# A change to a kernel

A Trainium2 kernel in raw Bass. Each change is traced through the code before it is run; then its result is given, and at the end why.

## The inputs

From the reference program:

~~~python
D_MODEL = 1024
BATCH = 1
SEQ = 512
DEPTH = 1
DEC_BATCH = 1
DEC_SEQ = 1024
PAST_LEN = 128
GRID_W = 64
N_ATTN_HEADS = 8
HEAD_DIM = 64
ATTN_WIDTH = N_ATTN_HEADS * HEAD_DIM
WIN_ROWS_MAX = 8
WIN_COLS = 16
CONV_WIDTH = D_MODEL - ATTN_WIDTH
CONV_GROUPS = 8
CONV_K = 31
IN_COLS = 3 * ATTN_WIDTH + 2 * CONV_WIDTH
N_EXPERTS = 16
EC_FACTOR = 2
D_EXPERT = 2816
N_MOD = 6
EPS = 1e-6
kernel_name = "hymba_na_conformer_ec_encoder"
_drawn_inputs = setup_inputs
def setup_inputs(seed: int = 0) -> dict:
    key = jax.random.key(seed)
    ks = jax.random.split(key, 24)
    f32 = jnp.float32
    nrm = lambda k, shape, s: (jax.random.normal(k, shape, f32) * s).astype(f32)
    return {
        "x_prompt": nrm(ks[0], (BATCH, SEQ, D_MODEL), 1.0),
        "x_sample": nrm(ks[1], (DEC_BATCH, DEC_SEQ, D_MODEL), 1.0),
        "c_prompt": nrm(ks[2], (BATCH, D_MODEL), 1.0),
        "c_sample": nrm(ks[3], (DEC_BATCH, D_MODEL), 1.0),
        "ada_w": nrm(ks[4], (D_MODEL, N_MOD * D_MODEL), 0.5 * D_MODEL ** -0.5),
        "ada_b": nrm(ks[5], (N_MOD * D_MODEL,), 0.01),
        "norm1_g": 1.0 + nrm(ks[6], (D_MODEL,), 0.01),
        "w_in": nrm(ks[7], (D_MODEL, IN_COLS), D_MODEL ** -0.5),
        "q_norm_g": 1.0 + nrm(ks[8], (HEAD_DIM,), 0.01),
        "k_norm_g": 1.0 + nrm(ks[9], (HEAD_DIM,), 0.01),
        "rpb": nrm(ks[10], (N_ATTN_HEADS, 2 * WIN_ROWS_MAX - 1, 2 * WIN_COLS - 1), 0.1),
        "conv_w": nrm(ks[11], (CONV_K, CONV_WIDTH), CONV_K ** -0.5),
        "conv_b": nrm(ks[12], (CONV_WIDTH,), 0.01),
        "conv_ln_g": 1.0 + nrm(ks[13], (CONV_WIDTH,), 0.01),
        "conv_ln_b": nrm(ks[14], (CONV_WIDTH,), 0.01),
        "w_out": nrm(ks[15], (D_MODEL, D_MODEL), D_MODEL ** -0.5),
        "norm2_g": 1.0 + nrm(ks[16], (D_MODEL,), 0.01),
        "w_router": nrm(ks[17], (D_MODEL, N_EXPERTS), D_MODEL ** -0.5),
        "w_gate": nrm(ks[18], (N_EXPERTS, D_MODEL, D_EXPERT), D_MODEL ** -0.5),
        "w_up": nrm(ks[19], (N_EXPERTS, D_MODEL, D_EXPERT), D_MODEL ** -0.5),
        "w_down": nrm(ks[20], (N_EXPERTS, D_EXPERT, D_MODEL), D_EXPERT ** -0.5),
    }
def setup_inputs(seed=0):
    import zlib
    import numpy as np
    out = dict(_drawn_inputs(seed))
    spreads = {}
    factors = {'ada_b': 6.957,
     'norm1_g': 8.0,
     'q_norm_g': 8.0,
     'k_norm_g': 8.0,
     'rpb': 8.0,
     'conv_b': 8.0,
     'conv_ln_g': 8.0,
     'conv_ln_b': 29.766,
     'norm2_g': 8.0}
    for name, (base, spread) in spreads.items():
        noise = np.random.default_rng([zlib.crc32(name.encode()), seed]).standard_normal(out[name].shape)
        drawn = base * np.exp(spread * noise) if base else spread * noise
        out[name] = jnp.asarray(drawn.astype(out[name].dtype))
    for name, factor in factors.items():
        out[name] = (out[name] * factor).astype(out[name].dtype)
    return out
~~~

## The kernel

This version passes the check below. Parts that the changes do not touch are left out, as marked.

~~~python
import itertools
from contextlib import ExitStack
import numpy as np
import concourse.bass as bass
from concourse import mybir
F32 = mybir.dt.float32
F32R = mybir.dt.float32r
U32 = mybir.dt.uint32
ALU = mybir.AluOpType
ACT = mybir.ActivationFunctionType
AX = mybir.AxisListType
P = 128
D = 1024
KD = D // P
PROMPT, SAMPLE = 512, 1024
TOKENS = PROMPT + SAMPLE
TILES = TOKENS // P
NCH = TOKENS // 512
MODS = 6
HEADS, DH = 8, 64
WA = HEADS * DH
WC = D - WA
IN_COLS = 3 * WA + 2 * WC
GRID_W, WIN_ROWS, WIN_COLS = 64, 8, 16
# ... lines 25 to 34 left out
Q_COLS, K_COLS = 16, 32
COL_BLOCKS = GRID_W // Q_COLS
KEY_COL0 = [min(max(Q_COLS * j - WIN_COLS // 2, 0), GRID_W - K_COLS) for j in range(COL_BLOCKS)]
ROW_SETS = [(0, 0, 0, 8, 8, 0), (PROMPT, 0, 0, 12, 16, 256), (PROMPT, 8, 4, 12, 16, 640)]
PATTERN = [0, 1, 1, 2]
BIAS_COLS = 1024
# ... lines 41 to 51 left out
MIX_ORDER = list(range(PROMPT // P, TILES)) + list(range(PROMPT // P))
# ... lines 53 to 64 left out
def program(nc, A, outs):
# ... lines 66 to 88 left out
    with g:
        ident = sb(g, "ident", [P, P])
        ones64 = sb(g, "ones64", [P, P])
        eps_col = sb(g, "eps_col", [P, 1])
# ... lines 93 to 108 left out
        store_counts = front(nc, A, sem, sb, ps, ada_d, rows_of, x_d, qk_d, conv_d, v_d, vw_d,
              ident, ones64, eps_col, vecs, convp, qkg, modv, modq, a1, a2, bias_p, bias_s, qk0, v)
        affT = sb(g, "affT", [80, SAMPLE // 2])
        o_ctx = ExitStack()
        with o_ctx:
# ... lines 114 to 134 left out
            mix(nc, A, sem, sb, ps, rows_of, x_d, y_d, conv_d, xhat_d, ident, eps_col, modv, a2, affT, attn,
                conv, wo, mh, ml, gate1, wr, w_raw, xt, h2, small, affP, vals, idxu)
        experts(nc, A, sem, sb, ps, y_d, ada_d, xhat_d, ident, vecs, modq, affT, vals, idxu)
Z_TILES = [("gate", 0), ("value", 0), ("gate", 1), ("value", 1), ("q", 0), ("k", 0), ("v", 0),
           ("gate", 2), ("value", 2), ("q", 1), ("k", 1), ("gate", 3), ("value", 3), ("v", 1), ("q", 2), ("k", 2),
           ("v", 2), ("q", 3), ("k", 3), ("v", 3)]
MOD_TURN = {3: 5, 4: 6}
MOD_COUNT = {3: 14, 4: 16}
AHEAD_MODS = 2
PAIRS_K = KD // 2
H_ORDER = ([(0, 0), (1, 0), (2, 0), (3, 0), (0, 1), (1, 1), (2, 1), (3, 1), (0, 2), (1, 2), (2, 2), (3, 2)] +
           [(k, n) for k in range(4, KD) for n in range(NCH)])
Z_COL0 = {"q": 0, "k": WA, "v": 2 * WA, "value": 3 * WA, "gate": 3 * WA + WC}
NZ = len(Z_TILES)
TAPS_STEP = 8
TAPS_PART = (3, 3, 2)
CONV_V = CONV_K - 1
CONV_DONE = [2 + (CONV_V * (j + 1) - 1) // TAPS_STEP for j in range(4)]
FIRST_TAP = {2 + CONV_V * j // TAPS_STEP: j for j in range(4)}
LN_STEP = [done + 1 for done in CONV_DONE]
def side_jobs():
    jobs = {s: [] for s in range(NZ + 3)}
    for i, (kind, j) in enumerate(Z_TILES):
        if kind in "qkv":
            jobs[i + 1] += [("turn" if kind == "v" else "ss", i, n) for n in range(NCH)]
    for j in range(4):
        m = LN_STEP[j]
        jobs[m] += [("mean", j, n) for n in range(NCH)]
        jobs[m + 1] += [("var", j, n) for n in range(NCH)]
    return jobs
def in_parts(jobs, s):
    per = -(-len(jobs[s]) // NCH)
    if s == NZ - 1:
        return [jobs[s][:1], jobs[s][1:], []]
    return [jobs[s][per * n:per * (n + 1)] for n in range(NCH)]
def front(nc, A, sem, sb, ps, ada_d, rows_of, x_d, qk_d, conv_d, v_d, vw_d,
          ident, ones64, eps_col, vecs, convp, qkg, modv, modq, a1, a2, bias_p, bias_s, qk0, v):
# ... lines 172 to 175 left out
    HALVES = 2 * MODS
# ... lines 177 to 192 left out
    z_act, z_dve = sem("z_out_act"), sem("z_out_dve")
    side_done, side_act = sem("side_done"), sem("side_out_act")
    pads_set, conv_taps = sem("pads_set"), sem("conv_taps")
    ln_cent, ln_sq, ln_r, ln_norm, ln_out = sem("ln_centred"), sem("ln_square"), sem("ln_rstd"), sem("ln_normed"), sem("ln_out")
# ... lines 197 to 199 left out
    LAST = NZ - 1
# ... lines 201 to 215 left out
    with ExitStack() as c:
# ... lines 217 to 231 left out
        psS = ps(c, "psS", [P, 2, 512])
# ... lines 233 to 236 left out
        cent64 = sb(c, "cent64", [P, P])
        def view(at, *dims):
# ... lines 239 to 241 left out
            flat_view = shared[:, at:at + size]
# ... lines 243 to 250 left out
        sqz, zg = view(0, 2, TOKENS), view(2 * TOKENS, 2, TOKENS)
        rr, lnr = view(4 * TOKENS, TOKENS), view(5 * TOKENS, TOKENS)
        at = 6 * TOKENS
        u1, acc1, sg, u0, acc0 = (view(at, UW), view(at + UW, AW), view(at + UW + AW, TOKENS),
                                  view(at + UW + AW + TOKENS, UW), view(at + 2 * UW + AW + TOKENS, AW))
        u, acc = (u0, u1), (acc0, acc1)
        U_P, U_S = 0, PROMPT + 2 * PAD
        A_P, A_S = 0, PROMPT + 2 * PAD
# ... lines 259 to 263 left out
        HALF_K = KD // 2
# ... lines 265 to 270 left out
        def x_turned_at(half):
            return psZ[:, 2 + 3 * half, :].rearrange("p (k q) -> p k q", q=P)
        def x_pairs_at(half):
            return psZ[:, 2 + 3 * half, :].rearrange("p (k a b) -> p k b a", a=P // 2, b=2)
        def kept_at(half, t):
            at = xhT[:, HALF_K * half:HALF_K * (half + 1), chunk(t // 4)].rearrange("p k (b a) -> p k b a", b=2)
            return at[:, :, :, t % 4 * (P // 2):(t % 4 + 1) * (P // 2)]
        def pair_turned_at(q):
            return psS[:, q % 2, 256:256 + P].rearrange("p (g r) -> p r g", r=P // CG)
        def rows_at(m):
            return psS[:, m % 2, 0:GC]
        def turned_at(m, grp):
            return psS[:, m % 2, 256:512].rearrange("p (b g r) -> p g b r", g=CG, r=P // CG)[:, :, :, grp]
# ... lines 284 to 291 left out
        def split_hi(act, ct):
# ... lines 293 to 295 left out
            act.activation(w_hi[:, ct % 2], w_raw[:, ct % WR], ACT.Copy).then_inc(w_hi_ready, 1)
# ... lines 297 to 300 left out
        def chunk(n):
            return slice(n * 512, (n + 1) * 512)
        def parts(store):
            return 2 if store[1] == "conv" else 2 * COL_BLOCKS if store[1] == "v" and Z_TILES[store[2]][1] < 2 else 1
        def conv_cols(n):
            at = A_P if n == 0 else A_S + (n - 1) * 512
            return slice(at, at + 512)
        def by_block(ap):
            return ap.rearrange("p (r j c) -> p j r c", j=COL_BLOCKS, c=Q_COLS)
        with nc.Block() as block:
# ... lines 311 to 314 left out
            def _(sp):
# ... lines 316 to 322 left out
                def load_aw(i):
                    sp.wait_ge(ada_half, i - PAIRS_K + 1 if i < PAIRS_K + HALF_SLOTS else i - HALF_SLOTS + 1)
                    m, half = divmod(i, 2)
                    sp.dma_start(aw[half_slot(i)], aw_v[:, 4 * half:4 * half + 4, m * D:(m + 1) * D]).then_inc(
# ... lines 327 to 362 left out
                for s in range(NZ + 3):
# ... lines 364 to 377 left out
                    while n < len(stores) and stores[n][0] == s:
# ... lines 379 to 383 left out
                        elif what == "v":
                            sp.wait_ge(v_out, NCH * (Z_TILES[i][1] + 1))
                            if Z_TILES[i][1] < 2:
                                for j in range(COL_BLOCKS):
                                    for row in range(2):
                                        store_v_window(sp, vw_d, zg[:, i % 2, :], j, row, Z_TILES[i][1], stored[n % 3])
# ... lines 390 to 392 left out
                        else:
                            sp.wait_ge(ln_out, i + 1)
                            sp.dma_start(conv_d[i, :, 0:PROMPT], acc[i % 2][:, A_P:A_P + PROMPT]).then_inc(stored[n % 3], 16)
                            sp.dma_start(conv_d[i, :, PROMPT:TOKENS], acc[i % 2][:, A_S:A_S + SAMPLE]).then_inc(stored[n % 3], 16)
                        n += 1
                    if s == LN_STEP[2] + 2:
# ... lines 399 to 405 left out
                        for h in range(2):
                            sp.dma_start(bias_p[:, h], A["bias"][h][:, :, 0:ROW_SETS[1][5]]).then_inc(bias_first, 16)
                            sp.dma_start(bias_s[:, h], A["bias"][h][:, :, ROW_SETS[1][5]:BIAS_COLS]).then_inc(bias_first, 16)
# ... lines 409 to 417 left out
            def _(pe):
                done = [0]
                def fill(bank, count):
                    for _ in range(count):
                        pe.matmul(bank[:, 0:P], ident[:, :], ident[:, :], start=True, stop=True)
                def turn_x(t):
                    pe.wait_ge(xn_ready, t + 1)
                    for half, kept in enumerate((xT_act, xT_dve)):
                        if t >= 1:
                            pe.wait_ge(kept, t)
                        for k in range(HALF_K):
                            at = (HALF_K * half + k) * P
                            mm = pe.transpose(x_turned_at(half)[:, k, :], xt[:, t, at:at + P], ident[:, :])
                        mm.then_inc(xT_done, 1)
                def ada_pair(q):
# ... lines 433 to 435 left out
                    for k in range(KD):
                        for g in range(CG):
                            mm = pe.matmul(psS[32 * g:32 * g + 32, q % 2, 0:P], cs[:, k, :],
                                           aw_pair[q][:, k, g * P:(g + 1) * P], start=(k == 0), stop=(k == KD - 1))
                    mm.then_inc(ada_half, 1)
                def turn_pair(q):
                    pe.wait_ge(ada_row, q + 1)
                    pe.transpose(psS[:, q % 2, 256:256 + P], ada_sb[:, q % 2, 0:P], ident[:, :]).then_inc(ada_turned, 1)
                def ada(i):
                    m, half = divmod(i, 2)
                    wait_half(pe, i)
                    if half == 0:
# ... lines 448 to 452 left out
                            pe.wait_ge(mod_ready, MOD_COUNT[m - 2])
                    for k in range(4):
                        for g in range(CG):
                            mm = pe.matmul(psS[32 * g:32 * g + 32, m % 2, 0:GC], cs[:, 4 * half + k, :],
                                           aw[half_slot(i)][:, k, g * GC:(g + 1) * GC], start=(half == 0 and k == 0),
                                           stop=(half == 1 and k == 3))
                    mm.then_inc(ada_half, 1)
                def turn_mod(m):
                    pe.wait_ge(ada_row, m + 1 + ROWS)
                    for b in range(2):
                        mm = pe.transpose(psS[:, m % 2, 256 + b * P:256 + (b + 1) * P], ada_sb[:, m % 2, b * P:(b + 1) * P], ident[:, :])
                    mm.then_inc(ada_turned, 1)
                def z_part(s, n, k):
                    bank = psZ[:, 3 * (s % 2) + n, :]
                    pe.matmul(bank, w_hi[:, s % 2, k, :], paired(h_hi[:, k, chunk(n)]), start=(k == 0), stop=False)
                    pe.matmul(bank, w_hi[:, s % 2, k, :], paired(h_lo[:, k, chunk(n)]), start=False, stop=False)
                    return pe.matmul(bank, w_lo[:, s % 2, k, :], paired(h_hi[:, k, chunk(n)]), start=False, stop=(k == KD - 1))
                def side(job):
                    i = index[job]
                    if i >= 2:
                        was, wj, wn = flat[i - 2][1]
                        if was in ("var", "ss"):
                            pe.wait_ge(side_act, sum(s_act[:i - 1]))
                        elif was == "mean":
                            pe.wait_ge(ln_cent, NCH * wj + wn + 1)
                        else:
                            pe.wait_ge(v_out, NCH * Z_TILES[wj][1] + wn + 1)
                    else:
                        pe.wait_ge(consts, CONSTS)
                        pe.wait_ge(ada_row, MODS + ROWS)
                        pe.wait_ge(mod_ready, MOD_COUNT[4])
                    kind, j, n = job
                    bank = psS[:, i % 2, :]
                    if kind == "mean":
                        pe.wait_ge(conv_taps, CONV_V * (j + 1))
                        mm = pe.matmul(bank, cent64[:, :], acc[j % 2][:, conv_cols(n)], start=True, stop=True)
                    elif kind == "var":
                        pe.wait_ge(ln_sq, NCH * j + n + 1)
                        mm = pe.matmul(bank, ones64[:, :], lnr[:, chunk(n)], start=True, stop=True)
                    elif kind == "ss":
                        pe.wait_ge(z_act, sum(acts[:j + 1]))
                        mm = pe.matmul(bank, ones64[:, :], sqz[:, j % 2, chunk(n)], start=True, stop=True)
                    else:
                        pe.wait_ge(z_act, sum(acts[:j + 1]) + (n if j == LAST else 0))
                        for b in range(4):
                            mm = pe.transpose(bank[:, b * P:(b + 1) * P],
                                              sqz[:, j % 2, (4 * n + b) * P:(4 * n + b + 1) * P], ident[:, :])
                    mm.then_inc(side_done, 1)
                    assert i == done[0]
                    done[0] += 1
                def both(k, n):
                    pe.wait_ge(h_lo_ready, H_ORDER.index((k, n)) + 1)
                    for s in range(2):
                        if k == 0 and n == 0:
                            pe.wait_ge(w_lo_ready, s + 1)
                        z_part(s, n, k)
                pe.wait_ge(c_loaded, 48)
                turn_x(0)
                turn_x(1)
# ... lines 512 to 587 left out
            def _(act):
# ... lines 589 to 591 left out
                act.dma_start(ones64[:, :], A["ones64"]).then_inc(consts, 16)
                act.dma_start(convp[:, :, :], A["conv_pack"]).then_inc(consts, 16)
                act.dma_start(cent64[:, :], A["cent64"]).then_inc(consts, 16)
# ... lines 595 to 598 left out
                def square_x(t):
# ... lines 600 to 603 left out
                    act.activation(st[:, 1, t:t + 1], st[:, 0, t:t + 1], ACT.Ln, bias=eps_col[:, :],
# ... lines 605 to 607 left out
                def keep_turned(t):
                    act.wait_ge(xT_done, 2 * t + 1)
                    act.activation(kept_at(0, t), x_pairs_at(0), ACT.Copy).then_inc(xT_act, 1)
                def modulate(k, n):
                    grp, cols = min(n, 1), chunk(n)
# ... lines 613 to 616 left out
                    act.activation(h_hi[:, k, cols], xhT[:, k, cols], ACT.Identity, bias=modv[:, grp, 0, k:k + 1],
# ... lines 618 to 655 left out
                def evacuate(s):
# ... lines 657 to 664 left out
                    elif kind in "qk":
                        act.activation(sqz[:, s % 2, :], prods, ACT.Square)
                        wait_row(act, s)
                        if kind == "q":
                            act.wait_ge(ada_row, 1)
                            for n in range(NCH):
                                m = act.activation(zg[:, s % 2, chunk(n)].rearrange("p (j r c) -> p j r c", j=COL_BLOCKS, c=Q_COLS),
# ... lines 672 to 675 left out
                    elif kind == "v" and s == LAST:
                        for n in range(NCH):
                            act.wait_ge(z_done, NZ + n)
                            act.activation(sqz[:, s % 2, chunk(n)], psZ[:, 3 * (s % 2) + n, :], ACT.Copy).then_inc(z_act, 1)
                    elif kind == "v":
                        act.activation(sqz[:, s % 2, :], prods, ACT.Copy).then_inc(z_act, 1)
                for s in range(NZ + 3):
# ... lines 683 to 685 left out
                    if s in FIRST_TAP:
                        j = FIRST_TAP[s]
                        act.wait_ge(z_dve, gated_by(j))
                        if j >= 2:
                            wait_store(act, "conv", j - 2)
                        act.activation(acc[j % 2], u[j % 2][:, 0:AW], ACT.Identity, bias=convp[:, j, CONV_K:CONV_K + 1],
                                       scale=convp[:, j, 0:1]).then_inc(first_taps, 1)
                    for job in jobs[s]:
                        kind, j, n = job
                        i = index[job]
                        if kind == "ss":
                            before = sum(1 for k, _ in Z_TILES[:j] if k in "qk")
                            if before:
                                act.wait_ge(qk_out, NCH * (before - 1) + n + 1)
                        if kind in ("var", "ss"):
                            act.wait_ge(side_done, i + 1)
                            row = lnr if kind == "var" else rr
                            act.activation(row[:, chunk(n)], psS[:, i % 2, :], ACT.Ln, bias=eps_col[:, :]).then_inc(side_act, 1)
                        if kind == "mean":
                            act.wait_ge(side_done, i + 1)
                            act.activation(acc[j % 2][:, conv_cols(n)], psS[:, i % 2, :], ACT.Copy).then_inc(ln_cent, 1)
                        if kind == "turn":
                            act.wait_ge(side_done, i + 1)
                            if n == 0:
                                wait_row(act, j)
                            act.activation(zg[:, j % 2, chunk(n)], psS[:, i % 2, :], ACT.Copy).then_inc(v_out, 1)
                    if s < NZ and early:
                        evacuate(s)
                    for job in jobs[s]:
                        kind, j, n = job
                        if kind in ("var", "ss"):
                            act.wait_ge(side_act, sum(s_act[:index[job] + 1]))
                            row, counter = (lnr, ln_r) if kind == "var" else (rr, qk_r)
                            act.activation(row[:, chunk(n)], row[:, chunk(n)], ACT.Exp, scale=-0.5).then_inc(counter, 1)
                    for job in jobs[s]:
                        kind, j, n = job
                        if kind == "mean":
                            act.wait_ge(ln_cent, NCH * j + n + 1)
                            if j >= 1:
                                act.wait_ge(ln_norm, NCH * j)
                            act.activation(lnr[:, chunk(n)], acc[j % 2][:, conv_cols(n)], ACT.Square).then_inc(ln_sq, 1)
                    for j in range(4):
                        if s == LN_STEP[j] + 1:
                            act.wait_ge(ln_norm, NCH * (j + 1))
                            act.activation(acc[j % 2], acc[j % 2], ACT.Silu, bias=convp[:, j, CONV_K + 2:CONV_K + 3],
# ... lines 731 to 734 left out
            def _(pool):
                pool.memset(eps_col[:, :], EPS).then_inc(const_set, 1)
# ... lines 737 to 739 left out
                for at in (U_P, U_P + PAD + PROMPT, U_S, U_S + PAD + SAMPLE):
                    m = pool.memset(u0[:, at:at + PAD], 0.0)
                m.then_inc(pads_set, 1)
                pool.wait_ge(ada_half, HALVES)
                for at in (U_P, U_P + PAD + PROMPT, U_S, U_S + PAD + SAMPLE):
                    m = pool.memset(u1[:, at:at + PAD], 0.0)
                m.then_inc(pads_set, 1)
            def tap(dve, j, t):
                src, dst = u[j % 2][:, t:t + AW], acc[j % 2]
# ... lines 749 to 755 left out
            def _(dve):
                taps = 0
                def pair_rows(q):
# ... lines 759 to 761 left out
                    dve.tensor_tensor(ada_sb[:, q % 2, 0:P], psS[:, q % 2, 0:P], pair_bias[:, q * P:(q + 1) * P],
                                      ALU.add).then_inc(ada_row, 1)
                def pair_mods(q):
                    dve.wait_ge(ada_turned, q + 1)
                    turned, ks = pair_turned_at(q), slice(2 * q, 2 * q + 2)
# ... lines 767 to 789 left out
                def mod_squares(m):
# ... lines 791 to 795 left out
                    for grp in range(2):
                        if m == 3:
                            last = dve.tensor_copy(modq[:, grp, 0, :], mod_sq[:, :, grp])
                        else:
                            last = dve.scalar_tensor_tensor(out=modq[:, grp, 1, :], in0=mod_sq[:, :, grp], scalar=1.0,
                                                            in1=vecs[:, 2 * KD:3 * KD], op0=ALU.add, op1=ALU.mult)
                    last.then_inc(modq_steps, 1)
# ... lines 803 to 809 left out
                def low_part(k, n):
                    i, grp, cols = H_ORDER.index((k, n)) + 1, min(n, 1), chunk(n)
                    dve.wait_ge(h_hi_ready, i)
                    dve.tensor_scalar(xhT[:, k, cols], xhT[:, k, cols], a1[:, grp, k:k + 1], modv[:, grp, 0, k:k + 1],
                                      ALU.mult, ALU.add).then_inc(hm_ready, 1)
                    dve.wait_ge(hm_ready, i)
                    dve.tensor_tensor(h_lo[:, k, cols], xhT[:, k, cols], h_hi[:, k, cols].bitcast(F32),
# ... lines 817 to 823 left out
                dve.tensor_scalar(qkg[:, 0:1], qkg[:, 0:1], DH ** -0.5, None, ALU.mult)
# ... lines 825 to 864 left out
                for s in range(1, NZ + 3):
# ... lines 866 to 885 left out
                    for job in jobs[s]:
                        kind, j, n = job
                        if kind == "var":
                            dve.wait_ge(ln_r, NCH * j + n + 1)
                            dve.tensor_tensor(acc[j % 2][:, conv_cols(n)], acc[j % 2][:, conv_cols(n)], lnr[:, chunk(n)],
                                              ALU.mult).then_inc(ln_norm, 1)
                        elif kind == "ss":
                            before = sum(1 for k, _ in Z_TILES[:j] if k in "qk")
                            dve.wait_ge(qk_r, NCH * before + n + 1)
                            out, r = zg[:, j % 2, chunk(n)], rr[:, chunk(n)]
# ... lines 896 to 914 left out
def store_v_window(sp, vw_d, tile, j, row, at, stored):
    first = row * GRID_W + KEY_COL0[j]
    sp.dma_start(vw_d[j].rearrange("(t r c) d -> c r t d", r=2, c=K_COLS)[:, row, :, at * P:(at + 1) * P],
# ... lines 918 to 921 left out
def load_v(sp, v, v_d, j, n0, n1, half, loaded):
    v_rows = v_d.rearrange("(n r c) d -> r c n d", r=4, c=GRID_W)
    cols = slice(half * (WA // 2), (half + 1) * (WA // 2))
    for r in range(4):
        sp.dma_start(v[r * K_COLS:(r + 1) * K_COLS, :, :].rearrange("p (n j) d -> p n j d", j=COL_BLOCKS)[:, n0:n1, j, cols],
                     v_rows[r, KEY_COL0[j]:KEY_COL0[j] + K_COLS, n0:n1, cols]).then_inc(loaded, 16)
def attend(nc, A, sem, sb, ps, store_counts, qk_d, v_d, vw_d, ada_d, conv_d, ident, attn, bias_p, bias_s, qk0, v, conv, wo, mh, ml, gate1, wr, w_raw):
# ... lines 929 to 943 left out
    FIRST = slice(MIX_ORDER[0] * P, (MIX_ORDER[0] + 1) * P)
    with ExitStack() as c:
# ... lines 946 to 956 left out
        bias = sb(c, "bias", [P, 4, 3, BIAS_COLS])
        psS = ps(c, "psSc", [P, 4, 512])
# ... lines 959 to 964 left out
        def bias_of(h, s, j):
            at, w = ROW_SETS[s][5], ROW_SETS[s][3] * K_COLS
            if h >= 2:
                return bias[:, (h - 2) % 4, PATTERN[j], at:at + w]
            if s == 0:
                return bias_p[:, h, PATTERN[j], :]
            at -= ROW_SETS[1][5]
            return bias_s[:, h, PATTERN[j], at:at + w]
        with nc.Block() as block:
            @block.sync
            def _(sp):
                def heads(t, cols, loaded):
                    if t >= 2:
                        sp.wait_ge(s_done, 2 * NB * (t - 1))
                    for w in range(2):
                        sp.dma_start(qk[t % 2][:, w, cols], qk_d[4 * w + t][:, cols]).then_inc(loaded, 16)
                def biases(h):
                    if h >= 6:
                        sp.wait_ge(s_biased, 2 * NB * 2)
                    sp.dma_start(bias[:, (h - 2) % 4], A["bias"][h]).then_inc(bias_loaded[(h - 2) % 4], 16)
# ... lines 985 to 988 left out
                heads(1, slice(0, TOKENS), qk_loaded[1])
# ... lines 990 to 994 left out
                for t in (2, 3):
                    heads(t, slice(0, TOKENS), qk_loaded[t])
# ... lines 997 to 1006 left out
            def _(pe):
                def scores(i):
                    h, b, s, j = unit(i)
                    t0, qr, kr, rows, _, _ = ROW_SETS[s]
# ... lines 1011 to 1014 left out
                    lo = DH * (h % 2)
                    at = t0 + qr * GRID_W + j * P
                    q = qk[h // 2 % 2][lo:lo + DH, 0, at:at + P]
                    k = qk[h // 2 % 2][lo:lo + DH, 1, t0 + kr * GRID_W:t0 + (kr + rows) * GRID_W].rearrange(
                        "p (r c) -> p r c", c=GRID_W)[:, :, KEY_COL0[j]:KEY_COL0[j] + K_COLS]
                    pe.matmul(psS[:, i % 4, 0:rows * K_COLS], q, k, start=True, stop=True).then_inc(s_done, 1)
# ... lines 1021 to 1027 left out
                def fill(bank, count):
                    for _ in range(count):
                        pe.matmul(bank[:, 0:P], ident[:, :], ident[:, :], start=True, stop=True)
                def pv(u):
                    h, b, s, j = unit(2 * u)
                    t0, qr, kr, rows, _, _ = ROW_SETS[s]
# ... lines 1034 to 1043 left out
                    for m in range(rows // 4):
                        for w in range(2):
                            mm = pe.matmul(psO[w * DH:(w + 1) * DH, u % 2, 0:P],
                                           v[:, (first + m) * COL_BLOCKS + j, (h + w) * DH:(h + w + 1) * DH], pT[:, u % 2, m, w, :],
                                           start=(m == 0), stop=(m == rows // 4 - 1))
# ... lines 1049 to 1061 left out
            def _(dve):
                for u in range(PAIRS + 4):
                    if u < PAIRS:
# ... lines 1065 to 1071 left out
                        for i in (2 * u, 2 * u + 1):
# ... lines 1073 to 1075 left out
                            dve.tensor_tensor_reduce(out=sc[:, i % 2, 0:w], in0=psS[:, i % 4, 0:w],
# ... lines 1077 to 1108 left out
            def _(act):
                def keep_turned(o):
# ... lines 1111 to 1114 left out
                    act.activation(pT[:, o % 2, 0:n, :, :].rearrange("p m w q -> p w m q"),
                                   psT[:, :, 0:n * P].rearrange("p w (m q) -> p w m q", q=P), ACT.Copy).then_inc(pT_out, 1)
                def w_hi(k):
                    act.wait_ge(w_loaded[k], 32)
                    act.activation(wo[:, k, 0, :], w_raw[:, k, :], ACT.Copy).then_inc(w_hi_ready, 1)
                for u in range(PAIRS + 2):
                    if u == PAIRS - 3:
                        act.wait_ge(conv_loaded, 16)
                        act.activation(mh[:, 0, 4:8], conv[:, 0, :, 0:P], ACT.Copy).then_inc(m_hi, 1)
                    if u == PAIRS:
                        act.wait_ge(o_out, PAIRS - COL_BLOCKS)
                        act.activation(mh[:, 0, 0:4], attn[:, :, FIRST], ACT.Copy).then_inc(m_hi, 1)
# ... lines 1127 to 1129 left out
                    if u < PAIRS:
                        w = ROW_SETS[unit(2 * u)[2]][3] * K_COLS
                        for i in (2 * u, 2 * u + 1):
# ... lines 1133 to 1137 left out
                            act.activation(pr[:, i % PR, 0:w], sc[:, i % 2, 0:w], ACT.Exp, bias=nm[:, i % 4:i % 4 + 1], scale=-1.0,
# ... lines 1139 to 1144 left out
def square_cols(row):
    return row.rearrange("p (q b i) -> p b q i", q=P // 32, i=32)
def top_op(dve, vals, idxu, affT, n, top_v, top_i, top_d):
    r, op = divmod(n, TOP_OPS)
    sl8 = slice(8 * r, 8 * r + 8)
# ... lines 1150 to 1159 left out
def mix(nc, A, sem, sb, ps, rows_of, x_d, y_d, conv_d, xhat_d, ident, eps_col, modv, a2, affT, attn,
# ... lines 1161 to 1177 left out
    with ExitStack() as c:
# ... lines 1179 to 1184 left out
        LAST = TILES - 1
        HALVES = (slice(0, D // 2), slice(D // 2, D))
# ... lines 1187 to 1194 left out
        with nc.Block() as block:
# ... lines 1196 to 1302 left out
            def _(act):
                def split(t):
# ... lines 1305 to 1308 left out
                    at = MIX_ORDER[t] * P
                    act.activation(mh[:, t % 2, 0:4], attn[:, :, at:at + P], ACT.Copy)
                    act.activation(mh[:, t % 2, 4:8], conv[:, t // 4, :, t % 4 * P:(t % 4 + 1) * P], ACT.Copy).then_inc(m_hi, 1)
                act.preload_act_table_set("natural_log_exp_and_others")
                for k in range(3, KD):
                    act.wait_ge(w_loaded[k], 32)
                    act.activation(w_hi[:, k, :], w_raw[:, k, :], ACT.Copy).then_inc(w_hi_ready, 1)
                def parts_out(t):
                    act.wait_ge(logit_done, 2 * t + 1)
                    act.activation(part, psL[:, 0, 256:256 + P], ACT.Copy).then_inc(part_out, 1)
                for s in range(TILES + 2):
                    if s >= 2:
                        parts_out(s - 2)
                    if s == TILES:
# ... lines 1323 to 1327 left out
                        act.activation(st[:, 1, LAST:LAST + 1], st[:, 0, LAST:LAST + 1], ACT.Ln, bias=st[:, 2, 1:2],
# ... lines 1329 to 1334 left out
                        act.activation(xh[:, LAST % 2, HALVES[1]], xt[:, LAST % XR, HALVES[1]], ACT.Copy,
                                       scale=st[:, 3, LAST:LAST + 1]).then_inc(xh_last, 1)
                    elif 1 <= s < TILES:
# ... lines 1338 to 1342 left out
                        act.activation(st[:, 1, t:t + 1], st[:, 0, t:t + 1], ACT.Ln, bias=eps_col[:, :],
# ... lines 1344 to 1346 left out
                    if s >= 2:
# ... lines 1348 to 1351 left out
                        act.activation(ex[:, t % 2, :], psL[:, 0, 0:EXPERTS], ACT.Exp, bias=lg[:, 1, t % 2:t % 2 + 1],
# ... lines 1353 to 1355 left out
                    if 1 <= s < TILES + 1:
# ... lines 1357 to 1360 left out
                        for k in range(KD if t < LAST else HALF_TURNS):
                            m = act.activation(h2[:, t % 2, k, :], psT[:, k // 4, (k % 4) * P:(k % 4 + 1) * P], ACT.Identity,
                                               bias=modv[:, group(MIX_ORDER[t]), 2, k:k + 1],
                                               scale=a2[:, group(MIX_ORDER[t]), k:k + 1])
                        m.then_inc(h2_ready, 1)
                    if s == LAST:
# ... lines 1367 to 1370 left out
                        act.activation(st[:, 2, 1:2], st[:, 2, 0:1], ACT.Identity, bias=eps_col[:, :], scale=1.0 / D).then_inc(ln_done, 1)
            @block.vector
            def _(dve):
                def split(t):
                    at = MIX_ORDER[t] * P
                    dve.wait_ge(m_hi, t + 2)
                    dve.tensor_tensor(ml[:, t % 2, 0:4], attn[:, :, at:at + P], mh[:, t % 2, 0:4].bitcast(F32),
# ... lines 1378 to 1389 left out
                def logits_back(t):
# ... lines 1391 to 1393 left out
                    at = 32 * routed_set(MIX_ORDER[t])
                    if t >= 2:
                        dve.wait_ge(aff_t, t - 1)
                    dve.tensor_scalar(af[:, t % 2, at:at + EXPERTS], ex[:, t % 2, :], lg[:, 3, t % 2:t % 2 + 1], None,
                                      ALU.mult).then_inc(aff_ready, 1)
                def keep_affinities(t):
                    at, cols = 32 * routed_set(MIX_ORDER[t]), slice((t % 4) * P, (t % 4 + 1) * P)
                    dve.wait_ge(aff_t, t + 1)
                    out = affT[at:at + EXPERTS, cols] if at or t == LAST else affP[:, cols]
                    dve.tensor_copy(out, psL[at:at + EXPERTS, 1, 0:P]).then_inc(aff_out, 1)
# ... lines 1404 to 1418 left out
                for s in range(1, TILES + 2):
# ... lines 1420 to 1438 left out
                    if s < TILES + 1:
                        t = s - 1
                        cols = slice(0, D) if t < LAST else HALVES[0]
# ... lines 1442 to 1445 left out
                        dve.tensor_scalar(xh[:, t % 2, cols], xt[:, t % XR, cols], st[:, 3, t:t + 1], None, ALU.mult).then_inc(xh_ready, 1)
# ... lines 1447 to 1467 left out
def experts(nc, A, sem, sb, ps, y_d, ada_d, xhat_d, ident, vecs, modq, affT, vals, idxu):
    RING_GU, RING_DN = 3, 3
    HS, DS = 4, 3
    AHEAD, BEHIND = 2, 2
# ... lines 1472 to 1482 left out
    gu_done, dn_done = sem("gate_up_done"), sem("down_done")
# ... lines 1484 to 1505 left out
    with ExitStack() as c:
# ... lines 1507 to 1543 left out
        with nc.Block() as block:
# ... lines 1545 to 1576 left out
            def _(pe):
# ... lines 1578 to 1583 left out
                own = slice(CAP_S - CAP_P, CAP_S)
# ... lines 1585 to 1604 left out
                fill(5)
                pe.wait_ge(sel_ready, 2)
                pe.wait_ge(xp_rest, 3)
                pe.wait_ge(merged, 7)
                fill(2)
                pe.wait_ge(merged, 8)
                for k in range(KD):
                    mm = pe.transpose(psG[:, k // 4, (k % 4) * P:(k % 4 + 1) * P], yp[:, k * P:(k + 1) * P], ident[:, :])
                mm.then_inc(x_turned, HALF)
                for k in range(KD):
                    if k % HALF == 0:
                        pe.wait_ge(s_sorted, k // HALF + 1)
                    mm = pe.transpose(psG[:, 2 + k // 4, (k % 4) * P:(k % 4 + 1) * P], ye[:, k * P:(k + 1) * P], ident[:, :])
                    if k % HALF == HALF - 1:
                        mm.then_inc(x_turned, HALF)
                fill(4)
                pe.wait_ge(merged, 10)
                fill(3)
                def gate_up(e, i, first, last, ahead=None):
                    a = i % 2
                    n = e * FT + i
                    if i == 0 and not first:
                        pe.wait_ge(x_lo, e + PARTS)
                    if not (first and i < 2):
                        pe.wait_ge(gu_sum, n - 1)
                    parts = PARTS if first and i == 0 else 1
                    for part, m in itertools.product(range(parts), range(2)):
                        if parts == PARTS and m == 0:
                            pe.wait_ge(x_lo, part + 1)
                        pe.wait_ge(gu_lo, 2 * n + m + 1)
                        bank = psG[:, 2 * a + m]
                        for k in range(part * KD // parts, (part + 1) * KD // parts):
                            wh, wl = (w[:, a, m, k * P:(k + 1) * P] for w in (w_hi, w_lo))
                            pe.matmul(bank[:, 0:2 * CAP], wh, xe[:, :, k, :, :].rearrange("p b s a -> p s a b"), start=(k == 0), stop=False,
                                      skip_group_check=True)
                            mm = pe.matmul(bank[:, 0:CAP], wl, xe[:, :, k, 0, :].rearrange("p b a -> p a b"), start=False, stop=(k == KD - 1),
                                           skip_group_check=True)
                            if ahead is not None and m == 1 and k in SMALL_AT:
                                if k == SMALL_AT[0]:
                                    pe.wait_ge(dn_lo, e * FT + ahead + 1)
                                    pe.wait_ge(hid_lo, e * FT + ahead + 1)
                                small_quarter(ahead, SMALL_AT.index(k))
                    mm.then_inc(gu_done, 1)
                def small_down(i, h, last):
                    return pe.matmul(psY[0:CAP_P, 2 + h, :], hs[:, i % HS, P:CAP], paired(d_lo[:, i % DS, h * 512:(h + 1) * 512]),
                                     start=False, stop=last, skip_group_check=True)
                def small_quarter(i, q):
                    h, half = divmod(q, 2)
                    cols = d_lo[:, i % DS, h * 512:(h + 1) * 512].rearrange("p (b a) -> p a b", b=2)[:, half * P:(half + 1) * P, :]
                    return pe.matmul(psY[0:CAP_P, 2 + h, half * 256:(half + 1) * 256], hs[:, i % HS, P:CAP], cols,
                                     start=False, stop=False, skip_group_check=True)
                def down(e, i, first, ahead):
                    n = e * FT + i
                    if not ahead:
                        pe.wait_ge(dn_lo, n + 1)
                        pe.wait_ge(hid_lo, n + 1)
                    if i == 0:
                        if first:
                            pe.wait_ge(merged, 7)
                        else:
                            pe.wait_ge(y_scaled, 4 * e)
                    st, en = i == 0, i == FT - 1
                    s_hi, pp, s_lo = (hs[:, i % HS, at * P:(at + 1) * P] for at in range(3))
                    for h in range(2):
                        wh, wl = (paired(w[:, i % DS, h * 512:(h + 1) * 512]) for w in (d_hi, d_lo))
                        pe.matmul(psY[:, h, :], s_hi, wh, start=st, stop=False)
                        pe.matmul(psY[:, h, :], s_hi, wl, start=False, stop=False)
                        pe.matmul(psY[:, h, :], s_lo, wh, start=False, stop=en)
                        mm = pe.matmul(psY[:, 2 + h, :], pp, wh, start=st, stop=en, skip_group_check=True)
                        if not ahead:
                            mm = small_down(i, h, en)
                    mm.then_inc(dn_done, 1)
                def expert(e, first, last):
                    for i in range(FT - 2):
                        ahead = i - BEHIND if i > BEHIND else None
                        gate_up(e, i, first, last, ahead)
                        if i == 0 and not first:
                            down(e - 1, FT - 1, e == 1, False)
                        if i >= BEHIND:
                            down(e, i - BEHIND, first, ahead is not None)
                    gate_up(e, FT - 2, first, last, FT - 2 - BEHIND)
                    gate_up(e, FT - 1, first, last, FT - 1 - BEHIND)
                    for i in range(FT - 2 - BEHIND, FT - 1):
                        down(e, i, first, i < FT - BEHIND)
                    if last:
                        down(e, FT - 1, first, False)
                for e in range(EXPERTS):
                    expert(e, e == 0, e == EXPERTS - 1)
            @block.gpsimd
            def _(pool):
                def gather_first():
                    pool.wait_ge(sel_ready, 1)
                    pool.indirect_dma_start(out=xg_p[0:CAP_P, :], out_offset=None, in_=xhat_d,
                                            in_offset=bass.IndirectOffsetOnAxis(ap=isel[0:CAP_P, 0:1], axis=0)).then_inc(g_loaded_p, 16)
                    pool.wait_ge(sel_ready, 2)
                    pool.indirect_dma_start(out=xg_s[:, :], out_offset=None, in_=xhat_d,
                                            in_offset=bass.IndirectOffsetOnAxis(ap=iall[:, 0:1], axis=0)).then_inc(g_loaded_s, 16)
                x_parts = xhat_d.rearrange("t (q d) -> (t q) d", q=SQ)
# ... lines 1703 to 1728 left out
                def expert(e, last):
# ... lines 1730 to 1732 left out
                    if not last:
# ... lines 1734 to 1737 left out
                    if not last:
# ... lines 1739 to 1743 left out
            def splits(e, i, last):
                if i + AHEAD < FT:
                    return e, i + AHEAD
                return None if last else (e + 1, i + AHEAD - FT)
            @block.scalar
            def _(act):
                def stage(e, k):
                    if k == 0:
                        act.wait_ge(x_turned, GROUPS * e + FIRST_TURNS)
                    for grp, cols in ((1, slice(0, P)), (0, slice(P, CAP))):
                        m = act.activation(xst[:, k, cols], xst[:, k, cols], ACT.Identity,
                                           bias=modq[:, grp, 0, k:k + 1], scale=modq[:, grp, 1, k:k + 1])
                    m.then_inc(xs_ready, 1)
                def hi(e, i, m):
# ... lines 1758 to 1762 left out
                    act.activation(w_hi[:, i % 2, m], raw_gu[:, s, m, i % 2], ACT.Copy).then_inc(gu_hi, 1)
                def hi_down(e, i, first):
# ... lines 1765 to 1770 left out
                    if not (first and back < 0):
                        act.wait_ge(dn_done, e * FT + back + 1)
                    act.activation(d_hi[:, i % DS], raw_dn[:, s, i % 2], ACT.Copy).then_inc(dn_hi, 1)
                def xsplit(e):
                    act.wait_ge(xs_ready, KD * (e + 1))
                    act.activation(xe[:, :, :, 0, :], in_pairs_of(xst[:, :, :]), ACT.Copy).then_inc(x_hi, 1)
                def yhalf(e):
                    act.wait_ge(pool_steps, 3 * e + 1)
                    act.wait_ge(dn_done, (e + 1) * FT)
                    act.activation(yp[0:CAP_P, :], psY[CAP_P:P, 2:4, :].rearrange("p a b -> p (a b)"), ACT.Copy).then_inc(y_half, 1)
                def step(e, i, first, last):
                    a = i % 2
                    n = e * FT + i
                    nxt = splits(e, i, last)
                    act.wait_ge(gu_done, n + 1)
                    act.activation(low[:, a], psG[:, 2 * a:2 * a + 2, CAP:2 * CAP], ACT.Copy).then_inc(gu_low, 1)
# ... lines 1787 to 1797 left out
                    if not (first and back < 0):
                        act.wait_ge(dn_done, e * FT + back + 1)
                    act.wait_ge(hid_done, n + 1)
                    act.activation(hs[:, i % HS, 0:CAP], hid[:, a, :], ACT.Copy).then_inc(hid_hi, 1)
                    if i < FT - 1:
                        hi_down(e, i, first)
                    if staged_in(i) is not None and not last:
# ... lines 1805 to 1808 left out
                def expert(e, first, last):
                    for i in range(FT):
                        if i == 1 and not first:
                            yhalf(e - 1)
                        step(e, i, first, last)
# ... lines 1814 to 1817 left out
                for ks in (slice(0, HALF), slice(HALF, KD)):
                    act.activation(ye[:, :].rearrange("p (b q i) -> p b q i", q=SQ, i=32)[:, ks], square_cols(xg_s)[:, ks],
                                   ACT.Copy).then_inc(s_sorted, 1)
                act.wait_ge(x_turned, 2 * HALF)
                for part in range(PARTS // 2):
                    for k in part_of(part):
                        m = act.activation(xst[:, k, 0:P], psG[:, 2 + k // 4, (k % 4) * P:(k % 4 + 1) * P], ACT.Identity,
                                           bias=modq[:, 1, 0, k:k + 1], scale=modq[:, 1, 1, k:k + 1])
# ... lines 1826 to 1828 left out
                    ks = slice(part_of(part)[0], part_of(part)[-1] + 1)
                    act.activation(xe[:, :, ks, 0, :], in_pairs_of(xst[:, ks, :]), ACT.Copy).then_inc(x_hi, 1)
                for part in range(PARTS // 2, PARTS):
                    act.wait_ge(merged, 9 + part)
                    ks = slice(part_of(part)[0], part_of(part)[-1] + 1)
                    act.activation(xe[:, :, ks, 0, :], in_pairs_of(xst[:, ks, :]), ACT.Copy).then_inc(x_hi, 1)
# ... lines 1835 to 1838 left out
            def _(dve):
# ... lines 1840 to 1880 left out
                def y_out(e):
# ... lines 1882 to 1885 left out
                    dve.wait_ge(dn_done, (e + 1) * FT)
# ... lines 1887 to 1894 left out
                def step(e, i, first, last):
                    a = i % 2
                    n = e * FT + i
                    nxt = splits(e, i, last)
# ... lines 1899 to 1918 left out
                    if j is not None and not last:
# ... lines 1920 to 1925 left out
                def expert(e, first, last):
                    for i in range(FT):
# ... lines 1928 to 1931 left out
                        step(e, i, first, last)
# ... lines 1933 to 1945 left out
                def lo_part(part):
                    ks = slice(part_of(part)[0], part_of(part)[-1] + 1)
# ... lines 1948 to 1968 left out
def bias_layout(rpb):
# ... lines 1970 to 1972 left out
    for t0, qr0, kr0, rows, grid_rows, at in ROW_SETS:
        for j in (0, 1, 3):
            for q in range(P):
# ... lines 1976 to 1978 left out
                for kr in range(rs, rs + WIN_ROWS):
                    a = (kr - r + WIN_ROWS - 1) * (2 * WIN_COLS - 1) + (cs - cq + WIN_COLS - 1)
                    b = at + (kr - kr0) * K_COLS + cs - KEY_COL0[j]
                    where[q, PATTERN[j], b:b + WIN_COLS] = np.arange(a, a + WIN_COLS)
    return np.ascontiguousarray(padded[:, where])
def in_pairs(w):
    halves = w.reshape(w.shape[:-1] + (w.shape[-1] // 512, 256, 2))
    return np.ascontiguousarray(np.swapaxes(halves, -1, -2)).reshape(w.shape)
def lay_out(inputs):
# ... lines 1988 to 2003 left out
    ahead = b.reshape(MODS, PAIRS_K, 2, P)[0:AHEAD_MODS].transpose(0, 2, 1, 3).reshape(4, AHEAD_MODS * 2 * P)
    later = b.reshape(MODS, 4, D // 4)[AHEAD_MODS:].transpose(1, 0, 2).reshape(4, -1)
    a["ada_bias"] = np.ascontiguousarray(np.concatenate([ahead, later], axis=1))
    a["ident"] = np.eye(P, dtype=np.float32)
    a["flip"] = np.ascontiguousarray(np.eye(P, dtype=np.float32)[::-1])
    a["ones64"] = np.kron(np.eye(P // DH), np.full((DH, DH), 1.0 / DH)).astype(np.float32)
    a["cent64"] = (np.eye(P) - np.asarray(a["ones64"])).astype(np.float32)
    a["qk_gain"] = np.stack([np.tile(np.asarray(inputs[n]), P // DH) for n in ("q_norm_g", "k_norm_g")], axis=1)
    per = np.concatenate([np.asarray(inputs["conv_w"])] + [np.asarray(inputs[n])[None] for n in
                         ("conv_b", "conv_ln_g", "conv_ln_b")], axis=0)
    a["conv_pack"] = np.ascontiguousarray(per.reshape(CONV_K + 3, 4, P).transpose(2, 1, 0))
    a["bias"] = bias_layout(np.asarray(inputs["rpb"]))
# ... lines 2016 to 2034 left out
~~~

## The check

Each version is built for the chip and then run in the instruction-level simulator with its race detector on. The run must end, and the outputs must be finite and agree with the reference within bounds. A version can fail by a data race, a semaphore race, a deadlock, NaN or inf, wrong values, a read of memory that it has not written, or a refusal by the build. The simulator fills memory that was never written with NaN and refuses most reads of bytes that still belong to an earlier tile.

## Change 1, to the kernel above

~~~diff
--- before.py
+++ after.py
@@ -152,6 +152,8 @@
 CONV_DONE = [2 + (CONV_V * (j + 1) - 1) // TAPS_STEP for j in range(4)]
 FIRST_TAP = {2 + CONV_V * j // TAPS_STEP: j for j in range(4)}
 LN_STEP = [done + 1 for done in CONV_DONE]
+FROM_TILES = ((slice(0, P), slice(0, P), slice(0, 256)), (slice(0, DH), slice(DH, P), slice(256, 512)),
+              (slice(DH, P), slice(0, DH), slice(256, 512)))
 def side_jobs():
     jobs = {s: [] for s in range(NZ + 3)}
     for i, (kind, j) in enumerate(Z_TILES):
@@ -467,6 +469,13 @@
                     pe.matmul(bank, w_hi[:, s % 2, k, :], paired(h_hi[:, k, chunk(n)]), start=(k == 0), stop=False)
                     pe.matmul(bank, w_hi[:, s % 2, k, :], paired(h_lo[:, k, chunk(n)]), start=False, stop=False)
                     return pe.matmul(bank, w_lo[:, s % 2, k, :], paired(h_hi[:, k, chunk(n)]), start=False, stop=(k == KD - 1))
+                def four_tiles(bank, weights, moving):
+                    for half, blk in ((0, 0), (1, 1), (0, 1), (1, 0)):
+                        rows = slice(DH * blk, DH * blk + DH)
+                        at = DH * (blk if half == 0 else 1 - blk)
+                        mm = pe.matmul(bank[at:at + DH, half * 256:half * 256 + 256], weights[rows, rows],
+                                       moving[rows, half * 256:half * 256 + 256], start=True, stop=True)
+                    return mm
                 def side(job):
                     i = index[job]
                     if i >= 2:
@@ -485,13 +494,13 @@
                     bank = psS[:, i % 2, :]
                     if kind == "mean":
                         pe.wait_ge(conv_taps, CONV_V * (j + 1))
-                        mm = pe.matmul(bank, cent64[:, :], acc[j % 2][:, conv_cols(n)], start=True, stop=True)
+                        mm = four_tiles(bank, cent64, acc[j % 2][:, conv_cols(n)])
                     elif kind == "var":
                         pe.wait_ge(ln_sq, NCH * j + n + 1)
-                        mm = pe.matmul(bank, ones64[:, :], lnr[:, chunk(n)], start=True, stop=True)
+                        mm = four_tiles(bank, ones64, lnr[:, chunk(n)])
                     elif kind == "ss":
                         pe.wait_ge(z_act, sum(acts[:j + 1]))
-                        mm = pe.matmul(bank, ones64[:, :], sqz[:, j % 2, chunk(n)], start=True, stop=True)
+                        mm = four_tiles(bank, ones64, sqz[:, j % 2, chunk(n)])
                     else:
                         pe.wait_ge(z_act, sum(acts[:j + 1]) + (n if j == LAST else 0))
                         for b in range(4):
@@ -700,10 +709,14 @@
                         if kind in ("var", "ss"):
                             act.wait_ge(side_done, i + 1)
                             row = lnr if kind == "var" else rr
-                            act.activation(row[:, chunk(n)], psS[:, i % 2, :], ACT.Ln, bias=eps_col[:, :]).then_inc(side_act, 1)
+                            for to, at, cols in FROM_TILES:
+                                m = act.activation(row[to, chunk(n)][:, cols], psS[at, i % 2, cols], ACT.Ln, bias=eps_col[at, :])
+                            m.then_inc(side_act, 1)
                         if kind == "mean":
                             act.wait_ge(side_done, i + 1)
-                            act.activation(acc[j % 2][:, conv_cols(n)], psS[:, i % 2, :], ACT.Copy).then_inc(ln_cent, 1)
+                            for to, at, cols in FROM_TILES:
+                                m = act.activation(acc[j % 2][to, conv_cols(n)][:, cols], psS[at, i % 2, cols], ACT.Copy)
+                            m.then_inc(ln_cent, 1)
                         if kind == "turn":
                             act.wait_ge(side_done, i + 1)
                             if n == 0:
~~~

### Trace

1. The diff, hunk by hunk.
 - `FROM_TILES`: three (destination partitions, source partitions, columns) triples. They are (0:128, 0:128, 0:256), (0:64, 64:128, 256:512) and (64:128, 0:64, 256:512).
 - `four_tiles(bank, weights, moving)`: four 64x64 matmuls of 256 columns each, into one `psS` bank.
 - `side`: "mean", "var" and "ss" call `four_tiles` in place of one 128x128 matmul. `side_done` is still incremented once, by the last matmul.
 - ACT for "var"/"ss": three `Ln` activations from `psS[:, i % 2]` into `lnr` or `rr`, with one `side_act` increment.
 - ACT for "mean": three copies into `acc[j % 2]`, with one `ln_cent` increment.

2. The loop of `four_tiles` by hand, with `at = DH * (blk if half == 0 else 1 - blk)`:
 - (0,0): weights rows and columns 0:64, moving 0:64 x 0:256, output partitions 0:64, columns 0:256. Array tile: row 0, column 0.
 - (1,1): weights 64:128, moving 64:128 x 256:512, at = 64*(1-1) = 0, output 0:64, columns 256:512. Array tile: row 64, column 0.
 - (0,1): weights 64:128, moving 64:128 x 0:256, output 64:128, columns 0:256. Array tile: row 64, column 64.
 - (1,0): weights 0:64, moving 0:64 x 256:512, at = 64, output 64:128, columns 256:512. Array tile: row 0, column 64.
 All 128 x 512 elements of the bank are written, each once.

3. Is dropping the off-diagonal weight blocks right? `a["ones64"] = np.kron(np.eye(P // DH), ...)` is block diagonal with 64x64 blocks, and `cent64` is `np.eye(P)` minus it. The off-diagonal blocks are zero in both, so the sum over 64 rows is the whole sum. Both matrices are symmetric. The values are right.

4. Does `FROM_TILES` undo the swap? In columns 256:512, partitions 0:64 hold the result of block 1 and partitions 64:128 that of block 0. The second triple moves 64:128 to 0:64, which is block 0 going home. The third moves 0:64 to 64:128, which is block 1 going home. Columns 0:256 are straight. The pairing is right.

5. Accumulation bits. Each matmul has `start=True`, so (1,1) clears the bits over the bank and quadrants 0 and 1 that (0,0) has just written. The clear leaves the data alone, and no later matmul adds to these columns. Nothing is lost.

6. Operands of the new activations. Source and destination start at partition 0 or 64, with 128 partitions in the first triple and 64 in the other two. The passing `yhalf` already moves `psY[CAP_P:P, ...]` to `yp[0:CAP_P, :]`, a partition shift on the same engine. The bias `eps_col[at, :]` follows the source partitions; all 128 entries are `EPS`, so source-side or destination-side reading gives one value. `row[to, chunk(n)][:, cols]` is 128 x 256 for the first triple and 64 x 256 for the other two, the same shape as `psS[at, i % 2, cols]`. PSUM is read, not written, by ACT.

7. Semaphore counts. `side_act` rises once per "var"/"ss" job, as `sum(s_act[:i - 1])` needs, and `ln_cent` once per "mean" job, as `NCH * wj + wn + 1` needs. The increment sits on the last of three ACT instructions; the ScalarE queue is strict FIFO, so the later `Exp` and `Square`, behind their waits, see all three. `side_done` sits on the last matmul; the Trainium skill's TensorE page says that matmuls start and end in program order, so it covers all four. The ACT reads are therefore behind all writes of the bank. Reuse of the bank by job i+2 waits on the same counters. This part closes.

8. New neighbours on TensorE: what separates (0,0) from (1,1)? There is no wait in the loop; the four `pe.matmul` calls follow each other directly. The first streams through rows 0:64 of the array and the second through rows 64:128. These are disjoint row groups, so the second's weights can be loaded while the first streams, and tiles of different position run concurrently, starting about 4 ns apart. Program order of starts and ends does not keep them from overlapping: 256 columns take over 100 ns even warm.

9. Where do these two write? Both into `bank[0:64, ...]`, quadrants 0 and 1 of one bank: columns 0:256 (bytes 0 to 1023) and columns 256:512 (bytes 1024 to 2047). Four bytes times 512 columns is the whole 2 KiB, so this is one bank, and the bytes are disjoint. Do disjoint columns save it? The Trainium skill, on PSUM, says that different row tiles may not access the same bank at the same time, that software has to synchronise them, and that two TensorE writes from different row tiles of one tiling mode into one bank x quadrant raise `PSUM_COLLISION`, at four or more fp32 columns per matmul. Disjoint columns are not an exemption, and 256 columns is far above four.

10. The other pairs. (1,1) and (0,1) share row tile 64 and differ in column tile, which is the allowed case. (0,1) at row 64 and (1,0) at row 0 both write partitions 64:128, quadrants 2 and 3, of the same bank: the same conflict again. So each call has two such adjacent pairs.

11. Did the old code have this? The old matmul used all 128 rows, hence one row tile. `ada_pair` puts four column tiles into one bank, but each with the full K of 128, so no two row tiles. `scores` uses rows `lo:lo + DH`, with `lo` 0 or 64, but writes `psS[:, i % 4]`, so neighbouring units go to different banks. The new code is the first visible place where two row tiles meet in one bank.

12. First occurrence. `side_jobs` puts the "ss" jobs of `("q", 0)`, i = 4, at step 5; "mean" and "var" jobs follow from `LN_STEP`. `Z_TILES` has "q" before any "v", so an early side job already runs `four_tiles` and meets the conflict. It does not depend on data.

13. Weighing. Values, partition mapping, counts, shapes and waits all hold. The one fault is two row tiles writing one PSUM bank x quadrant with nothing between them, in each "mean", "var" and "ss" job, a PSUM bank conflict. The remaining doubt is whether the race check covers two writes of the same engine to disjoint columns; if it does not, the values come out right and the version passes. The forecast is a reported bank conflict in the first side job that uses `four_tiles`.

Verdict before the run: it fails with a data race (chance of passing: 27 in 100).

### Result

The version failed with a data race.

~~~text
PsumBankConflict: PSUM bank conflict (core 0): PE WRITE(psS) and the earlier PE WRITE(psS) both use PSUM bank 6, partitions 0-31, and nothing orders them: the earlier instruction is PE instruction #745 and engine PE is only synchronized with PE instructions through #720. PSUM collision: two Tensor Engine matmuls from different row tiles (stationary operands at SBUF partitions 0 and 64, tiling mode 64x64) write the same PSUM bank quadrant (partitions 0-63 and 0-63) without ordering. The PE array runs different row tiles of one tiling mode concurrently; on trn2 this is NRT error 1004 (PSUM_COLLISION) at 4 or more fp32 columns per matmul and silently wrong sums at 1-2 columns.
Prior Instruction I-1045 :  PE Matmult wait:S[z_out_act]>=3 out=[dt.float32@psS_set:[[1024, 64], [1, 256]]] in=[dt.float32@shared_set:[[17408, 64], [1, 256]], dt.float32@ones64_set:[[128, 64], [1, 64]]] start_tensor_calc=True stop_tensor_calc=True tile_size=(64, 64) tile_position=(0, 0) 
Current Instruction I-1046 :  PE Matmult out=[dt.float32@psS_set+256:[[1024, 64], [1, 256]]] in=[dt.float32@shared_set+1114368:[[17408, 64], [1, 256]], dt.float32@ones64_set+8256:[[128, 64], [1, 64]]] start_tensor_calc=True stop_tensor_calc=True tile_size=(64, 64) tile_position=(64, 0) 
~~~

## Why change 1 failed

Another version passed the same check. Against the failing version (the hunks that bear on the fault; 4 others are left out):

~~~diff
--- before.py
+++ after.py
@@ -152,8 +152,6 @@
 CONV_DONE = [2 + (CONV_V * (j + 1) - 1) // TAPS_STEP for j in range(4)]
 FIRST_TAP = {2 + CONV_V * j // TAPS_STEP: j for j in range(4)}
 LN_STEP = [done + 1 for done in CONV_DONE]
-FROM_TILES = ((slice(0, P), slice(0, P), slice(0, 256)), (slice(0, DH), slice(DH, P), slice(256, 512)),
-              (slice(DH, P), slice(0, DH), slice(256, 512)))
 def side_jobs():
     jobs = {s: [] for s in range(NZ + 3)}
     for i, (kind, j) in enumerate(Z_TILES):
@@ -469,13 +467,6 @@
                     pe.matmul(bank, w_hi[:, s % 2, k, :], paired(h_hi[:, k, chunk(n)]), start=(k == 0), stop=False)
                     pe.matmul(bank, w_hi[:, s % 2, k, :], paired(h_lo[:, k, chunk(n)]), start=False, stop=False)
                     return pe.matmul(bank, w_lo[:, s % 2, k, :], paired(h_hi[:, k, chunk(n)]), start=False, stop=(k == KD - 1))
-                def four_tiles(bank, weights, moving):
-                    for half, blk in ((0, 0), (1, 1), (0, 1), (1, 0)):
-                        rows = slice(DH * blk, DH * blk + DH)
-                        at = DH * (blk if half == 0 else 1 - blk)
-                        mm = pe.matmul(bank[at:at + DH, half * 256:half * 256 + 256], weights[rows, rows],
-                                       moving[rows, half * 256:half * 256 + 256], start=True, stop=True)
-                    return mm
                 def side(job):
                     i = index[job]
                     if i >= 2:
@@ -494,13 +485,13 @@
                     bank = psS[:, i % 2, :]
                     if kind == "mean":
                         pe.wait_ge(conv_taps, CONV_V * (j + 1))
-                        mm = four_tiles(bank, cent64, acc[j % 2][:, conv_cols(n)])
+                        mm = pe.matmul(bank, cent64[:, :], acc[j % 2][:, conv_cols(n)], start=True, stop=True)
                     elif kind == "var":
                         pe.wait_ge(ln_sq, NCH * j + n + 1)
-                        mm = four_tiles(bank, ones64, lnr[:, chunk(n)])
+                        mm = pe.matmul(bank, ones64[:, :], lnr[:, chunk(n)], start=True, stop=True)
                     elif kind == "ss":
                         pe.wait_ge(z_act, sum(acts[:j + 1]))
-                        mm = four_tiles(bank, ones64, sqz[:, j % 2, chunk(n)])
+                        mm = pe.matmul(bank, ones64[:, :], sqz[:, j % 2, chunk(n)], start=True, stop=True)
                     else:
                         pe.wait_ge(z_act, sum(acts[:j + 1]) + (n if j == LAST else 0))
                         for b in range(4):
@@ -709,14 +700,10 @@
                         if kind in ("var", "ss"):
                             act.wait_ge(side_done, i + 1)
                             row = lnr if kind == "var" else rr
-                            for to, at, cols in FROM_TILES:
-                                m = act.activation(row[to, chunk(n)][:, cols], psS[at, i % 2, cols], ACT.Ln, bias=eps_col[at, :])
-                            m.then_inc(side_act, 1)
+                            act.activation(row[:, chunk(n)], psS[:, i % 2, :], ACT.Ln, bias=eps_col[:, :]).then_inc(side_act, 1)
                         if kind == "mean":
                             act.wait_ge(side_done, i + 1)
-                            for to, at, cols in FROM_TILES:
-                                m = act.activation(acc[j % 2][to, conv_cols(n)][:, cols], psS[at, i % 2, cols], ACT.Copy)
-                            m.then_inc(ln_cent, 1)
+                            act.activation(acc[j % 2][:, conv_cols(n)], psS[:, i % 2, :], ACT.Copy).then_inc(ln_cent, 1)
                         if kind == "turn":
                             act.wait_ge(side_done, i + 1)
                             if n == 0:
~~~

`four_tiles` issues four 64x64 matmuls with nothing between them. The message names the first two. One is (half, blk) = (0, 0), with weights and moving rows from partition 0. The other is (1, 1), with rows from partition 64. Since `at = DH * (blk if half == 0 else 1 - blk)` is 0 for both, both write partitions 0 to 63 of one `psS` bank, columns 0:256 and 256:512. The printed offsets agree: `ones64_set+8256` is 64*128+64, and `shared_set+1114368` is 64*17408+256. I-1045 and I-1046 are neighbours with tile positions (0, 0) and (64, 0), and I-1046 carries no wait. Disjoint columns do not help.

The rule is in the Trainium skill's PSUM page and in the message: TensorE writes from different row tiles of one tiling mode into one bank and quadrant must be ordered by software. By `kind`, offsets and `z_out_act` the job is likely the first "ss" job, ("q", 0) with n = 0.

The passing version deletes `four_tiles` and restores one `pe.matmul(bank, ones64[:, :], ...)` or `cent64[:, :]` over all 128 rows, so one row tile writes the bank. `FROM_TILES` and its split activations go with it. This cures the fault. A chip would be harmed: both sources give error 1004 at four or more fp32 columns, and here there are 256 (not run on a chip).

The trace in hindsight. The forecast was right. Steps 8 and 9 decided it: adjacent row tiles 0 and 64, same bank, partitions 0 to 63, disjoint columns no exemption. The message confirms that pair and settles step 13's doubt whether same-engine writes to disjoint bytes are checked. Step 10's second pair, (0, 1) with (1, 0), follows from the same code but was not reported. Step 7 takes strict FIFO of ScalarE as completion order for three activations with one increment, which is an inference the run does not test. Step 11 on `scores` rests partly on left-out lines: `unit` and the waits before bank reuse are not printed.

To carry over. When one full-row TensorE matmul is split into row tiles, list for each matmul the stationary start partition and the output bank and quadrants; different row tiles of one tiling mode in one bank and quadrant need ordering even where the columns are disjoint.
